# A change to a kernel

A Trainium2 kernel in raw Bass. Each change is traced through the code before it is run; then its result is given, and at the end why.

## The inputs

From the reference program:

~~~python
D_MODEL = 2048
BATCH = 1
SEQ = 256
DEPTH = 2
MIX = D_MODEL
HALF = MIX // 2
HEAD_DIM = 128
N_HEADS = HALF // HEAD_DIM
POOL_WINDOWS = (2, 4, 8, 16)
POOL_GROUPS = len(POOL_WINDOWS)
POOL_GW = HALF // POOL_GROUPS
MOBA_BLOCK = 256
MOBA_TOPK = 3
MOBA_Q_CHUNK = 64
DSA_TOPK_MAX = 256
DSA_IDX_HEADS = 8
DSA_IDX_DIM = 64
DSA_Q_CHUNK = 128
CONV_WIDTH = 31
N_EVEN = (DEPTH + 1) // 2
N_ODD = DEPTH // 2
EVEN_WIDTHS = (HALF, HALF, HALF, HALF, MIX)
EVEN_IN = 4 * HALF + MIX
ODD_WIDTHS = (HALF, HALF, HALF, DSA_IDX_HEADS * DSA_IDX_DIM, DSA_IDX_HEADS, DSA_IDX_DIM, HALF, HALF, MIX)
ODD_IN = 5 * HALF + DSA_IDX_HEADS * DSA_IDX_DIM + DSA_IDX_HEADS + DSA_IDX_DIM + MIX
EPS = 1e-6
NEG_INF = -1e30
kernel_name = 'hybrid_pool_moba_dsa_conformer_trunk'
_drawn_inputs = setup_inputs
def setup_inputs(seed: int = 0) -> dict:
    key = jax.random.key(seed)
    ks = jax.random.split(key, 18)
    f32 = jnp.float32
    def nrm(k, shape, s):
        return jax.random.normal(k, shape, f32) * s
    return {
        'x': nrm(ks[0], (BATCH, SEQ, D_MODEL), 1.0),
        'c': nrm(ks[1], (BATCH, D_MODEL), 1.0),
        'norm_g': 1.0 + nrm(ks[2], (DEPTH, D_MODEL), 0.02),
        'ada_w': nrm(ks[3], (DEPTH, D_MODEL, 3 * D_MODEL), 0.5 * D_MODEL ** -0.5),
        'ada_b': nrm(ks[4], (DEPTH, 3 * D_MODEL), 0.02),
        'w_out': nrm(ks[5], (DEPTH, MIX, D_MODEL), MIX ** -0.5),
        'ev_w_in': nrm(ks[6], (N_EVEN, D_MODEL, EVEN_IN), D_MODEL ** -0.5),
        'pool_w': nrm(ks[7], (N_EVEN, POOL_GROUPS, POOL_GW, POOL_GW), POOL_GW ** -0.5),
        'pool_scale': 1.0 + nrm(ks[8], (N_EVEN, HALF), 0.1),
        'moba_qn': 1.0 + nrm(ks[9], (N_EVEN, HEAD_DIM), 0.02),
        'moba_kn': 1.0 + nrm(ks[10], (N_EVEN, HEAD_DIM), 0.02),
        'od_w_in': nrm(ks[11], (N_ODD, D_MODEL, ODD_IN), D_MODEL ** -0.5),
        'dsa_qn': 1.0 + nrm(ks[12], (N_ODD, HEAD_DIM), 0.02),
        'dsa_kn': 1.0 + nrm(ks[13], (N_ODD, HEAD_DIM), 0.02),
        'conv_w': nrm(ks[14], (N_ODD, CONV_WIDTH, HALF), CONV_WIDTH ** -0.5),
        'conv_b': nrm(ks[15], (N_ODD, HALF), 0.02),
        'conv_ln_g': 1.0 + nrm(ks[16], (N_ODD, HALF), 0.02),
        'conv_ln_b': nrm(ks[17], (N_ODD, HALF), 0.02),
    }
def setup_inputs(seed=0):
    import zlib
    import numpy as np
    out = dict(_drawn_inputs(seed))
    spreads = {}
    factors = {'norm_g': 5.089,
     'ada_b': 2.986,
     'pool_scale': 3.602,
     'moba_qn': 8.0,
     'moba_kn': 8.0,
     'dsa_qn': 8.0,
     'dsa_kn': 8.0,
     'conv_b': 8.0,
     'conv_ln_g': 8.0,
     'conv_ln_b': 8.0}
    for name, (base, spread) in spreads.items():
        noise = np.random.default_rng([zlib.crc32(name.encode()), seed]).standard_normal(out[name].shape)
        drawn = base * np.exp(spread * noise) if base else spread * noise
        out[name] = __import__('jax').numpy.asarray(drawn.astype(out[name].dtype))
    for name, factor in factors.items():
        out[name] = (out[name] * factor).astype(out[name].dtype)
    return out
~~~

## The kernel

This version passes the check below. Parts that the changes do not touch are left out, as marked.

~~~python
from contextlib import ExitStack
import concourse.bass as bass
from concourse import mybir
F32 = mybir.dt.float32
F32R = mybir.dt.float32r
ALU = mybir.AluOpType
ACT = mybir.ActivationFunctionType
AX_X = mybir.AxisListType.X
P = 128
D_MODEL = 2048
SEQ = 256
HALF = D_MODEL // 2
KC = D_MODEL // P
HC = HALF // P
QT = SEQ // P
# ... lines 16 to 21 left out
CONV_WIDTH = 31
PAD = CONV_WIDTH - 1
KEYS = P + SEQ
U0, Q0, V0, G0, O0 = 0, 8, 24, 32, 48
# ... lines 26 to 28 left out
K0, K1 = Q0 + 8, Q1 + 8
# ... lines 30 to 39 left out
WIDE = (12, 8)
UNSPLIT = WIDE[0]
# ... lines 42 to 60 left out
def conv_plan():
    ops = [(2 * m + s, k) for m in range(HC // 2) for k in range(CONV_WIDTH) for s in range(2)]
    plan, n = {}, 0
    for w0, w1, taps in ((72, 86, 7), (86, 94, 8), (94, 98, 3), (98, 101, 8), (101, 102, 4), (102, 104, 7),
                         (104, 106, 4), (106, 110, 6)):
        for w in range(w0, w1):
            plan[w] = ops[n:n + taps]
            assert all(w > max(AB1 + 2 * j + 1, AB1 + WIDE[1] - 1) for j, _ in plan[w])
# ... lines 69 to 71 left out
def build(nc, xT, params, pool_w, w_slabs, ada_units, x1_dram, outT):
    ctx = ExitStack()
    with ctx:
        def sb(name, shape, dt=F32):
            return ctx.enter_context(nc.sbuf_tensor(name, shape, dt))
        def sem(name):
            return ctx.enter_context(nc.semaphore(name))
# ... lines 79 to 87 left out
        X = sb("X", [P, KC, SEQ])
        V = sb("V", [P, QT, HALF])
        Y = sb("Y", [P, HC, SEQ])
        U = sb("U", [P, HC, PAD + SEQ])
# ... lines 92 to 120 left out
        rc = sb("rc", [P, 16])
        psum = [ctx.enter_context(nc.psum_tensor(f"bank{i}", [P, 512], F32)) for i in range(8)]
        Z, S, PT, O, M, XB = psum[0:2], psum[2:4], psum[4], psum[5], psum[6], psum[7]
        squares = SP[:, 0, 0:SEQ]
        VX = V[:].rearrange("p a (b t) -> p (a b) t", t=SEQ)
        KT = X[:, HC:2 * HC, :].rearrange("p a t -> p (a t)").rearrange("p (q n) -> p q n", q=QT)
        PW = V[:].rearrange("p a (b c) -> p (a b) c", c=512).rearrange("p g (k n) -> p g k n", k=2)
        poolA, poolB = (t[:].rearrange("p a b -> p (a b)")[:, 0:2 * (SEQ + 16)].rearrange("p (c t) -> p c t", c=2)
                        for t in (SP, PTs))
        par_in, x_in, pw_in = sem("par_in"), sem("x_in"), sem("pw_in")
        raw_in = [sem(f"raw_in{i}") for i in range(4)]
        y_in = [sem(f"y_in{i}") for i in range(2)]
        ada_in = [sem(f"ada_in{i}") for i in range(8)]
        hi_done = sem("hi_done")
        lo_done = sem("lo_done")
        pe_half = sem("pe_half")
        z_free = [sem(f"z_free{i}") for i in range(2)]
        ada_done = sem("ada_done")
        acc_zero = sem("acc_zero")
        mod_sum = sem("mod_sum")
        half_sum = sem("half_sum")
        mod_done = sem("mod_done")
# ... lines 143 to 148 stand in the diff
        stat_done = sem("stat_done")
        var_ready = sem("var_ready")
        root_done = sem("root_done")
        diag_ready = sem("diag_ready")
        spread = sem("spread")
        rr_ready = sem("rr_ready")
        r_copied = sem("r_copied")
        q_read = sem("q_read")
        s_read = sem("s_read")
        xr_done = sem("xr_done")
        h_done = sem("h_done")
        hhi_done = sem("hhi_done")
        hlo_done = sem("hlo_done")
        qk_stat = sem("qk_stat")
        tanh_done = sem("tanh_done")
        gated = sem("gated")
        ghi_done, glo_done = sem("ghi_done"), sem("glo_done")
        gain_ready = sem("gain_ready")
        xr_in = [sem(f"xr_in{i}") for i in range(4)]
        store = [sem(f"store{i}") for i in range(4)]
        last_store = sem("last_store")
        d_ready, pool_mm, pool_out = sem("d_ready"), sem("pool_mm"), sem("pool_out")
# ... lines 171 to 183 left out
        def run(eng, w0, w1, step):
            with eng.Fori(0, (w1 - w0) // 2) as t:
                step(w0, t)
                step(w0 + 1, t)
            if (w1 - w0) % 2:
                step(w1 - 1, None)
# ... lines 190 to 196 left out
        def unit_at(n):
# ... lines 198 to 202 left out
            return Y[:, 4 * (slot - 6):4 * (slot - 5), :].rearrange("p a t -> p (a t)")
# ... lines 204 to 208 left out
        def x_written(eng, layer, count):
            last = (O0, O1)[layer] + count - 1
            for w in (last - 1, last):
                eng.wait_ge(z_free[w % 2], w // 2 + 2)
# ... lines 213 to 218 left out
        def spare_half(half):
            return Y[:, 4 * half:4 * half + 4, :].rearrange("p a (b n) -> p (a b) n", n=P)
        def load_spare(eng):
            eng.wait_ge(ada_done, FIRST + 4)
            for half in range(2):
                eng.dma_start(spare_half(half), w_slabs[UNSPLIT:UNSPLIT + 1, :, 8 * half:8 * half + 8, :]
                              .rearrange("a p k n -> p (a k) n")).then_inc(y_in[half], 16)
        def load_slab(eng, w, t):
            for half in range(2):
                slot = half_slot(w, half)
                if w == UNSPLIT + 2:
                    eng.wait_ge(pe_half, 2 * (w - 2) + half + 1)
                    eng.sem_inc(raw_in[slot], 16)
                elif w > UNSPLIT:
                    eng.wait_ge(lo_done, 2 * now(w, t) + half + 1)
                    if w == UNSPLIT + 1:
# ... lines 235 to 237 left out
                k0 = K0 if w < V0 else K1
# ... lines 239 to 248 left out
        def _(sp):
            sp.sem_inc(lo_done, 4 + 2 * UNSPLIT)
# ... lines 251 to 274 left out
            load_slab(sp, UNSPLIT - 2, None)
            load_slab(sp, UNSPLIT - 1, None)
            load_spare(sp)
            load_units(*units_at(10), None)
            load_slab(sp, UNSPLIT + 2, None)
            load_slab(sp, UNSPLIT + 1, None)
# ... lines 281 to 285 left out
            for w0, w1 in ((13, 14), (14, 22), (22, 34), (34, 48), (48, 62), (62, 72),
# ... lines 287 to 291 left out
                else:
                    run(sp, w0, w1, step)
            for j in range(KC - 4, KC):
                w = O1 + j
                sp.wait_ge(z_free[w % 2], w // 2 + 2)
# ... lines 297 to 299 left out
        def _(pool):
            n = [0]
            def own(ins):
                n[0] += 1
                ins.then_inc(pool_self, 1)
                pool.wait_ge(pool_self, n[0])
            pool.memset(acc[:, 0, :], 0.0).then_inc(acc_zero, 1)
            pool.memset(acc[:, 1, :], 0.0).then_inc(acc_zero, 1)
            pool.memset(tab[:], 1.0).then_inc(const, 1)
            pool.memset(ones[:], 1.0).then_inc(const, 1)
            own(pool.memset(ident[:], 0.0))
            pool.affine_select(out=ident[:], in_=ident[:], compare_op=ALU.not_equal, fill=1.0, base=0,
                               pattern=[[-1, P]], channel_multiplier=1).then_inc(const, 1)
            pool.memset(U[:, :, 0:PAD], 0.0).then_inc(const, 1)
            pool.iota(rc[:], pattern=[[1, 16]], base=1, channel_multiplier=0,
                      allow_small_or_imprecise_dtypes=True).then_inc(const, 1)
            for c0, c1, q0 in ((0, P, 0), (P, KEYS, P)):
                own(pool.iota(D[:, c0:c1], pattern=[[1, c1 - c0]], base=-q0, channel_multiplier=-1,
                              allow_small_or_imprecise_dtypes=True))
                own(pool.affine_select(out=D[:, c0:c1], in_=D[:, c0:c1], compare_op=ALU.is_ge, fill=-BIG,
                                       base=q0, pattern=[[-1, c1 - c0]], channel_multiplier=1))
# ... lines 321 to 326 stand in the diff
                    a = HC * layer + h
                    if a >= 2:
                        pool.wait_ge(s_added, a - 1)
                    pool.tensor_scalar(DS[:, a % 2, :], mask[:], 2.0 ** -(h + 1), None, ALU.mult)\
                        .then_inc(ds_ready, 1)
            def load_x(layer, m):
                src = xT if layer == 0 else x1_dram
                if m >= 2:
                    pool.wait_ge(pv_done, HC * (layer + 1))
                    out = VX[:, 4 * (m - 2):4 * (m - 1), :]
                elif layer == 0:
                    pool.wait_ge(d_ready, 4)
                    out = U[:, 4 * m:4 * (m + 1), PAD:PAD + SEQ]
                else:
                    pool.wait_ge(ln_out, HC)
                    out = U[:, 4 * m:4 * (m + 1), PAD:PAD + SEQ]
                pool.dma_start(out, src[:, 4 * m:4 * m + 4, :]).then_inc(xr_in[m], 16)
            def add_square(j):
                pool.wait_ge(sq_done, KC + j + 1)
                if j == 0:
                    own(pool.tensor_copy(squares, T[:, 0, :]))
                else:
                    own(pool.tensor_tensor(squares, squares, T[:, j % 2, :], ALU.add))
                pool.sem_inc(stat_done, 1)
            def store_x(layer, m):
                x_written(pool, layer, 4 * (m + 1))
                pool.dma_start((x1_dram if layer == 0 else outT)[:, 4 * m:4 * m + 4, :],
                               X[:, 4 * m:4 * m + 4, :]).then_inc(store[m], 16)
            clear(2)
            clear(3)
# ... lines 357 to 362 stand in the diff
            slopes(0, range(0, 2))
            clear(7)
            slopes(0, range(2, HC))
            load_x(0, 2)
            load_x(0, 3)
            own(pool.memset(PTs[:, 0, :], 0.0))
            for c0, c1, q0 in ((0, P, 0), (P, KEYS, P)):
                pool.affine_select(out=PTs[:, 0, c0:c1], in_=PTs[:, 0, c0:c1], compare_op=ALU.is_ge,
                                   fill=NEG_INF, base=q0, pattern=[[-1, c1 - c0]],
                                   channel_multiplier=1).then_inc(cm_ready, 1)
            clear(8)
            pool.wait_ge(pt_done, HC)
            add_square(0)
            add_square(1)
            clear(9)
            for m in range(3):
                for j in range(4 * m + 2, 4 * m + 6):
                    add_square(j)
                store_x(0, m)
            clear(10)
            store_x(0, 3)
            clear(11)
            pool.wait_ge(z_free[KW1 % 2], KW1 // 2 + 2)
# ... lines 386 to 399 left out
        def _(act):
            act.sem_inc(pe_half, 4)
            act.sem_inc(hi_done, 2 * UNSPLIT)
            n = [0]
            def own(ins):
                n[0] += 1
                ins.then_inc(act_seq, 1)
                act.wait_ge(act_seq, n[0])
            def hi(w, t, halves=(0, 1)):
                for half in halves:
                    slot = half_slot(w, half)
                    if w == UNSPLIT:
# ... lines 412 to 415 left out
                    if w >= UNSPLIT + 2:
# ... lines 417 to 444 left out
            def evict_qk(w, t, q0, kind, layer):
# ... lines 446 to 449 left out
                act.activation(T[:, w % 2, :], Z[w % 2][:, 0:SEQ], ACT.Square).then_inc(z_free[w % 2], 1)
            def evict_k(w, k0):
                pair = (w - k0) // 2
                if (w - k0) % 2:
# ... lines 454 to 457 left out
                    if pair:
                        b = (k0 + pair - 1) % 2
                        act.wait_ge(z_free[b], (k0 + 1 - b) // 2 + 1 + 2 * ((pair - 1) // 2 + 1))
# ... lines 461 to 464 left out
                    ins.then_inc(z_free[(k0 + pair) % 2], 2)
            def evict_v(w, v0, layer):
                pair = (w - v0) // 2
                if (w - v0) % 2:
                    product(w, None)
                    act.activation(V[:, :, 2 * P * pair:2 * P * (pair + 1)],
                                   Z[(v0 + pair) % 2][:].rearrange("p (a b) -> p a b", a=QT), ACT.Copy)\
                       .then_inc(z_free[(v0 + pair) % 2], 2)
# ... lines 473 to 516 left out
            def pool_evict(g):
                act.wait_ge(pool_mm, g + 1)
                for o in range(2):
                    j = 2 * g + o
                    act.activation(Y[:, j, :], PT[:, o * SEQ:(o + 1) * SEQ], ACT.Copy,
                                   scale=par[:, C_PSC + j:C_PSC + j + 1]).then_inc(pool_out, 1)
# ... lines 523 to 526 left out
            for l in range(2):
                own(act.activation(qgain[:, l:l + 1], par[:, C_QK + 2 * l:C_QK + 2 * l + 1], ACT.Copy,
# ... lines 529 to 542 left out
            for c0, c1, slabs in ((0, 2, (2,)), (2, 4, (3, 4)), (4, 8, (5, 6)), (8, 10, (7,)), (10, 12, (8, 9))):
                full_h(range(c0, c1))
                for w in slabs:
                    load_slab(act, w, None)
            full_h(range(12, 14))
            full_h(range(14, 16))
            hi(12, None)
            act.wait_ge(pe_half, 2 * WIDE[0] + 4)
            act.wait_ge(hlo_done, KC)
            for s in range(8):
                read = act.activation(U[:, s, PAD:PAD + SEQ], wide(s), ACT.Copy)
                if s < 4:
                    read.then_inc(z_free[s // 2], 3)
                else:
                    read.then_inc(s_read, 1)
                if s == 1:
                    hi(13, None)
            for i in range(4):
                act.activation(X[:, i, :], wide(8 + i), ACT.Copy, scale=qgain[:, 0:1])
                act.activation((T, SG)[i // 2][:, i % 2, :], wide(8 + i), ACT.Square).then_inc(q_read, 1)
            hi(14, None)
            act.wait_ge(qk_stat, 4)
# ... lines 565 to 577 stand in the diff
                    evict_v(w, V0, 0)
# ... lines 579 to 585 stand in the diff
                    round_gated(w - 1, None, G0, 0)
            step_g(37, None, G0, 0)
            run(act, 38, O0, lambda w, t: step_g(w, t, G0, 0))
            def square_new(j, t):
                w = O0 + j
                act.wait_ge(z_free[w % 2], bank_uses(w, t) + 2)
                act.wait_ge(stat_done, KC + now(j, t) - 1)
                act.activation(T[:, j % 2, :], flat(X[:, bass.ds(now(j, t), 1), :]), ACT.Square)\
                   .then_inc(sq_done, 1)
            def step_o0(w, t):
                hi(w + AHEAD, t, (0,))
                square_new(w - O0 - 1, t)
                hi(w + AHEAD, t, (1,))
            round_gated(O0 - 1, None, G0, 0)
            hi(O0 + AHEAD, None)
            step_o0(49, None)
            run(act, 50, AB1 - 2, step_o0)
            step_o0(AB1 - 2, None)
            hi(AB1 + 1, None, (0,))
            square_new(KC - 2, None)
            warm(ACT.Sqrt)
# ... lines 607 to 618 left out
            def step_ab(w, t):
# ... lines 620 to 622 left out
                if w % 2 == 0:
                    if t is not None or pair > 0:
                        act.wait_ge(u_done, pair if t is None else pair + t)
                    act.activation(T[:, 0, :], Z[0][:, 0:SEQ], ACT.Copy, scale=0.5).then_inc(z_free[0], 1)
                else:
                    act.activation(T[:, 1, :], Z[1][:, 0:SEQ], ACT.Tanh, scale=0.5).then_inc(z_free[1], 1)
# ... lines 629 to 631 left out
            act.wait_ge(pe_half, 2 * (AB1 + WIDE[1]) + 4)
            for pair in range(4):
# ... lines 634 to 636 left out
                for out, s, func in ((half_a, 2 * pair, ACT.Copy), (tanh_b, 2 * pair + 1, ACT.Tanh)):
                    read = act.activation(out, wide(s), func, scale=0.5)
                    if pair < 2:
                        read.then_inc(z_free[pair], 2)
                    else:
                        read.then_inc(s_read, 1)
# ... lines 643 to 645 left out
            run(act, 74, QI1, step_ab)
            def step_qi(w, t):
                hi(w + AHEAD, t)
                product(w, t)
                act.activation(QI[:, bass.ds(now(w, t) - QI1, 1), :].rearrange("p a t -> p (a t)"),
                               Z[w % 2][:, 0:SEQ], ACT.Copy).then_inc(z_free[w % 2], 1)
            run(act, QI1, KW1, step_qi)
            hi(KW1 + AHEAD, None)
            product(KW1, None)
            act.activation(KW[:], Z[KW1 % 2][:, 0:SEQ], ACT.Copy).then_inc(z_free[KW1 % 2], 1)
# ... lines 656 to 671 left out
            def normed(chunks):
                for j in chunks:
                    act.wait_ge(ln_mul, j + 1)
                    act.activation(U[:, j, 0:SEQ], Y[:, j, :], ACT.Tanh, bias=lnh[:, HC + j:HC + j + 1],
                                   scale=lnh[:, j:j + 1])
                    act.activation(Y[:, j, :], Y[:, j, :], ACT.Identity,
                                   bias=par[:, C_LB + j:C_LB + j + 1],
                                   scale=par[:, C_LG + j:C_LG + j + 1]).then_inc(ln_act, 1)
            for w in range(V1, 117):
# ... lines 681 to 692 left out
                if w == 111:
                    act.wait_ge(ln_sub, 1)
                    act.activation(U[:, :, 0:SEQ], Y[:], ACT.Square).then_inc(ln_sq, 1)
# ... lines 696 to 700 left out
            run(act, 119, O1, lambda w, t: step_g(w, t, G1, 1))
            round_gated(O1 - 1, None, G1, 1)
            hi(O1 + AHEAD, None)
            run(act, O1 + 1, N_SLABS - AHEAD, lambda w, t: hi(w + AHEAD, t))
        @block.tensor
        def _(pe):
            for b in range(2):
                pe.sem_inc(z_free[b], 1)
# ... lines 709 to 712 left out
            def slab(w, t, ahi, alo, gated_last=None, between=None):
                out = Z[w % 2][:, 0:SEQ]
                pe.wait_ge(z_free[w % 2], bank_uses(w, t) + 1)
                for half in range(2):
                    s = half_slot(w, half)
                    pe.wait_ge(lo_done, 2 * now(w, t) + half + 1 + 4)
# ... lines 719 to 728 left out
            def slab_both(w, t, gated_last=None, between=None):
                out = Z[w % 2]
                pe.wait_ge(z_free[w % 2], bank_uses(w, t) + 1)
                for half in range(2):
                    s = half_slot(w, half)
                    pe.wait_ge(lo_done, 2 * now(w, t) + half + 1 + 4)
# ... lines 735 to 749 left out
            def wide_chunk(layer, w0, c):
                count = WIDE[layer]
                pe.wait_ge(hhi_done, KC * layer + c + 1)
                for s in range(count):
                    half, k = (count * c + s) // 8, (count * c + s) % 8
                    slot = half_slot(w0, half)
                    if s == 0 or k == 0:
                        pe.wait_ge(lo_done, 2 * w0 + half + 1 + 4)
# ... lines 758 to 767 left out
            def unsplit_chunk(c):
                pe.wait_ge(h_done, c + 1)
                for s in range(WIDE[0]):
                    half, k = (WIDE[0] * c + s) // 8, (WIDE[0] * c + s) % 8
# ... lines 772 to 811 left out
            def qk_stats(w, t, q0):
                pe.wait_ge(z_free[w % 2], bank_uses(w, t) + 2)
# ... lines 814 to 817 left out
            def pool_product(g):
                if g == 0:
                    pe.wait_ge(pw_in, 16)
                pe.wait_ge(d_ready, g + 1)
                if g:
                    pe.wait_ge(pool_out, 2 * g)
                for o in range(2):
                    for k in range(2):
                        ins = mm(PT[:, o * SEQ:(o + 1) * SEQ], PW[:, g, k, o * P:(o + 1) * P],
                                 Y[:, 2 * g + k, :], start=(k == 0), stop=(k == 1))
                ins.then_inc(pool_mm, 1)
            def slab_v(w, v0, keys=False):
# ... lines 830 to 832 left out
                if not second:
                    pe.wait_ge(z_free[b], (v0 + 1 - b) // 2 + 1 + 2 * (pair // 2))
                for half in range(2):
                    s = half_slot(w, half)
                    pe.wait_ge(lo_done, 2 * w + half + 1 + 4)
# ... lines 838 to 853 left out
            def attend(layer, v0, w):
# ... lines 855 to 863 left out
                if 0 <= i < HC:
                    a = HC * layer + i
                    pe.wait_ge(kmul, a + 1)
                    if i == 0:
                        pe.wait_ge(s_read, 4 * (layer + 1))
# ... lines 869 to 885 left out
                if 0 <= i - 2 < HC:
# ... lines 887 to 889 left out
                    pe.wait_ge(z_free[b], (v0 + 1 - b) // 2 + 1 + 2 * (h // 4 + 1))
# ... lines 891 to 896 left out
            def logits(hh):
                c, p0 = hh // 2, IDX_DIM * (hh % 2)
                keys = KW if p0 == 0 else KI
                if hh == 0:
                    pe.wait_ge(z_free[KW1 % 2], KW1 // 2 + 2)
                    pe.wait_ge(s_read, 8)
# ... lines 903 to 933 left out
                unsplit_chunk(c)
            unsplit_chunk(12)
            unsplit_chunk(13)
            pe.wait_ge(ada_done, UNITS * 4 + 4)
            for j in range(4, HC):
                reduce_part(3, j)
            keep_warm(6, M)
            unsplit_chunk(14)
            unsplit_chunk(15)
            def slab_stat(q0):
                def step(w, t):
                    slab_h(w, t)
                    qk_stats(w - 1, t, q0)
                return step
            slab_h(12, None)
            for i in range(4):
                pe.wait_ge(q_read, i + 1)
                for q in range(QT):
                    ins = mm(M[:, q * KC + i:q * KC + i + 1], (T, SG)[i // 2][:, i % 2, q * P:(q + 1) * P],
                             ones[:, 0:1], start=True, stop=True)
                ins.then_inc(qk_stat, 1)
# ... lines 955 to 968 stand in the diff
                if w == V0 + 4:
                    reduce_piece(5)
                if w < G0:
# ... lines 972 to 979 stand in the diff
            run(pe, 43, O0, slab_h)
            pe.wait_ge(glo_done, KC - 2)
            slab(48, None, ghi, glo, KC)
            slab_g(49, None)
            slab(50, None, ghi, glo, between=with_piece(7))
            run(pe, 51, AB1, slab_g)
            pe.wait_ge(stat_done, 2 * KC - 2)
            by_token(M, squares, True, False)
            x_stat(2 * KC - 2)
            for j in range(4):
                reduce_part(8, j)
            x_stat(2 * KC - 1)
            for j in range(4, HC):
                reduce_part(8, j)
            keep_warm(4)
            spread_token(1)
            keep_warm(6)
            pe.wait_ge(s_added, HC)
            for c in range(KC):
                if c == 2 * GROUP:
                    reduce_piece(9)
                wide_chunk(1, AB1, c)
            run(pe, AB1 + WIDE[1], KW1, slab_h)
            slab_h(KW1, None)
            slab_h(85, None)
            pe.wait_ge(z_free[KW1 % 2], KW1 // 2 + 2)
# ... lines 1006 to 1016 left out
            for w in range(V1, 117):
                if w < G1:
                    slab_v(w, V1)
                elif w == 113:
                    pe.wait_ge(ln_sq, 1)
                    slab(w, None, hhi, hlo, between=lambda c: c < HC and
                         by_token(XB, U[:, c, 0:SEQ], c == 0, c == HC - 1))
# ... lines 1024 to 1027 left out
                if w == 110:
                    pe.wait_ge(conv_seq, N_TAPS)
                    for j in range(HC):
                        ins = mm(XB[:, 0:SEQ], ones[:], Y[:, j, :], start=(j == 0), stop=(j == HC - 1))
# ... lines 1032 to 1034 left out
            run(pe, 117, 124, slab_h)
# ... lines 1036 to 1038 left out
            run(pe, 126, 133, slab_both)
            slab_both(133, None, between=with_piece(11))
            run(pe, 134, N_SLABS, slab_both)
        @block.vector
        def _(dve):
            n = [0]
            def seq(ins):
                n[0] += 1
                ins.then_inc(dve_seq, 1)
            def settle():
                dve.wait_ge(dve_seq, n[0])
            def lo(w, t, halves=(0, 1)):
                for half in halves:
                    s = half_slot(w, half)
                    dve.wait_ge(hi_done, 2 * now(w, t) + half + 1)
                    source = spare_half(half) if w == UNSPLIT else raw[:, s]
                    dve.tensor_tensor(wlo[:, s], source, whi[:, s].bitcast(F32), ALU.subtract)\
                        .then_inc(lo_done, 1)
            def add_units(first, count, t):
                for u in range(count):
# ... lines 1059 to 1063 left out
                    dve.scalar_tensor_tensor(acc[:, p % 2, :], unit_at(first + u), cact[:, bass.ds(k, 1)],
                                             acc[:, p % 2, :], ALU.mult, ALU.add).then_inc(ada_done, 1)
# ... lines 1066 to 1071 left out
            def half_units(first, count):
                for unit in range(first, first + count):
# ... lines 1074 to 1078 left out
                    seq(dve.scalar_tensor_tensor(out, unit_at(unit)[:, 0:half], cact[:, k:k + 1], out,
                                                 ALU.mult, ALU.add))
                    settle()
                    dve.scalar_tensor_tensor(out, unit_at(unit)[:, half:], cact[:, k + 1:k + 2], out,
                                             ALU.mult, ALU.add).then_inc(ada_done, 1)
            def keep_cols(p, c0, c1):
                return dve.tensor_tensor(mod[:, p * HC + c0:p * HC + c1], O[:, c0:c1],
                                         par[:, C_ADAB + p * HC + c0:C_ADAB + p * HC + c1], ALU.add)
# ... lines 1087 to 1089 left out
            def gain_cols(layer, g, h0, h1):
# ... lines 1091 to 1095 left out
                return dve.scalar_tensor_tensor(out, scales, 1.0, gain, ALU.add, ALU.mult)
# ... lines 1097 to 1099 left out
            def rsqrt(i, cols, src, count, keys=None):
                a, s, r, y = (st[:, k, 0:cols] for k in (0, 1, 2, 3))
                if keys is not None:
                    parts = a.rearrange("p (q n) -> p q n", q=QT)
                    seq(dve.tensor_scalar(parts[:, :, HC:KC], keys, 1.0 / count, EPS, ALU.mult, ALU.add))
                    a, src = parts[:, :, 0:HC], src.rearrange("p (q n) -> p q n", q=QT)[:, :, 0:HC]
                    settle()
                dve.tensor_scalar(a, src, 1.0 / count, EPS, ALU.mult, ALU.add).then_inc(var_ready, 1)
                a = st[:, 0, 0:cols]
                dve.wait_ge(root_done, i + 1)
                seq(dve.reciprocal(r, s))
                settle()
                seq(dve.tensor_tensor(y, r, r, ALU.mult))
                settle()
                seq(dve.scalar_tensor_tensor(st[:, 4, 0:cols], y, -0.5, a, ALU.mult, ALU.mult))
                settle()
                seq(dve.scalar_tensor_tensor(rr[:, 0:cols], st[:, 4, 0:cols], 1.5, r, ALU.add, ALU.mult))
                settle()
            def token_diag():
                for q in range(QT):
                    ins = dve.tensor_scalar(KD[:, q, :], ident[:], rr[:, q:q + 1], None, ALU.mult)
                ins.then_inc(diag_ready, 1)
            def norm_x(layer, j):
# ... lines 1123 to 1127 left out
                dve.scalar_tensor_tensor(X[:, j, :], X[:, j, :], hgain[:, j:j + 1], factors,
                                         ALU.mult, ALU.mult).then_inc(xr_done, 1)
            def lower_h(layer, j):
# ... lines 1131 to 1133 left out
                if layer == 0:
                    dve.tensor_tensor(hlo[:, j, :], X[:, j, :], hhi[:, j, :].bitcast(F32), ALU.subtract)\
                       .then_inc(hlo_done, 1)
                    return
                dve.scalar_tensor_tensor(hlo[:, j, :], X[:, j, :], mod[:, col:col + 1],
                                         hhi[:, j, :].bitcast(F32), ALU.add, ALU.subtract).then_inc(hlo_done, 1)
# ... lines 1140 to 1145 left out
            def gate(w, t, g0, layer):
                i = KC * layer + now(w, t) - g0
                half, j = (w - g0) // HC, now(w, t) - g0 - HC * ((w - g0) // HC)
                src = (Y, X)[half] if layer == 0 else (X, Y)[half]
                factor = 0.25 if (layer == 1 and half == 1) else 0.5
                dve.wait_ge(tanh_done, i + 1)
                dve.scalar_tensor_tensor(SG[:, w % 2, :], T[:, w % 2, :], 1.0, Z[w % 2][:, 0:SEQ],
                                         ALU.add, ALU.mult).then_inc(z_free[w % 2], 1)
                if src is X and t is None:
                    dve.wait_ge(o_copied, i + 1 - HC * (1 + layer) if layer == 0 else HC + (w - g0) + 1)
                dve.wait_ge(z_free[w % 2], bank_uses(w, t) + 2)
                dve.scalar_tensor_tensor(SG[:, w % 2, :], flat(src[:, bass.ds(j, 1), :]), factor,
                                         SG[:, w % 2, :], ALU.mult, ALU.mult).then_inc(gated, 1)
            def split_gated(w, t, g0, layer):
                c = now(w, t) - g0
                dve.wait_ge(ghi_done, KC * layer + c + 1)
                dve.tensor_tensor(flat(glo[:, bass.ds(c, 1), :]), SG[:, w % 2, :],
                                  flat(ghi[:, bass.ds(c, 1), :]).bitcast(F32), ALU.subtract)\
                    .then_inc(glo_done, 1)
            def add_x(w, t, o0, layer):
                j = now(w, t) - o0
                second, seg = (w - o0) // HC, (w - o0) % HC
                dve.wait_ge(pe_half, 2 * now(w, t) + 2 + 4)
                gcol = GATE[layer] * HC
                seg = seg if t is None else seg + 2 * t
                x = VX[:, bass.ds(seg, 1), :] if second else U[:, bass.ds(seg, 1), PAD:PAD + SEQ]
                out, factor = flat(X[:, bass.ds(j, 1), :]), mod[:, bass.ds(gcol + j, 1)]
                if layer == 1:
                    seq(dve.scalar_tensor_tensor(out, Z[w % 2][:, 0:SEQ], factor, flat(x), ALU.mult, ALU.add))
                    settle()
                    dve.scalar_tensor_tensor(out, Z[w % 2][:, SEQ:2 * SEQ], factor, out,
                                             ALU.mult, ALU.add).then_inc(z_free[w % 2], 1)
# ... lines 1178 to 1208 stand in the diff
                    dve.wait_ge(kb_done, a + 1)
                    dve.tensor_scalar(KT[:, :, (i + 1) * P:(i + 2) * P],
                                      M[:, 0:SEQ].rearrange("p (q n) -> p q n", q=QT),
                                      par[:, C_QK + 2 * layer + 1:C_QK + 2 * layer + 2], None,
                                      ALU.mult).then_inc(kmul, 1)
                if 0 <= i < HC:
                    a = HC * layer + i
                    dve.wait_ge(scored, a + 1)
                    dve.wait_ge(ds_ready, a + 1)
                    if a >= 2:
                        dve.wait_ge(pt_done, a - 1)
                    for q, (c0, c1) in enumerate(((0, P), (P, KEYS))):
                        ins = dve.scalar_tensor_tensor(SP[:, a % 2, c0:c1], S[a % 2][:, c0:c1],
                                                       rr[:, KC * q + i:KC * q + i + 1], DS[:, a % 2, c0:c1],
                                                       ALU.mult, ALU.add)
                        if q:
                            ins.then_inc(s_added, 1)
                        else:
                            seq(ins)
                if 0 <= i < HC:
                    settle()
                    dve.wait_ge(s_added, a0(layer, i) + 1)
                    for q, (c0, c1) in enumerate(((0, P), (P, KEYS))):
# ... lines 1232 to 1235 left out
                        else:
                            seq(ins)
            def a0(layer, i):
                return HC * layer + i
            def divide(layer, i):
                if 0 <= i < HC:
                    a = HC * layer + i
                    dve.wait_ge(exp_done, 2 * (a + 1))
                    seq(dve.reciprocal(rl[:, i % 2, :], ls[:, i % 2, :]))
                    settle()
                    for q, (c0, c1) in enumerate(((0, P), (P, KEYS))):
                        ins = dve.tensor_scalar(SP[:, i % 2, c0:c1], SP[:, i % 2, c0:c1], rl[:, i % 2, q:q + 1],
                                                None, ALU.mult)
                        ins.then_inc(p_scaled, 1)
            plan = conv_plan()
            taps = [0]
            def conv(w):
                for j, k in plan.get(w, ()):
                    wcol = C_CW + j * CONV_WIDTH + k
                    if k == 0:
                        dve.wait_ge(u_done, max(4, j + 1))
                        ins = dve.tensor_scalar(Y[:, j, :], U[:, j, 0:SEQ], par[:, wcol:wcol + 1],
                                                par[:, C_CB + j:C_CB + j + 1], ALU.mult, ALU.add)
                    else:
                        dve.wait_ge(conv_seq, taps[0] - 1)
                        ins = dve.scalar_tensor_tensor(Y[:, j, :], U[:, j, k:k + SEQ], par[:, wcol:wcol + 1],
                                                       Y[:, j, :], ALU.mult, ALU.add)
                    ins.then_inc(conv_seq, 1)
                    taps[0] += 1
            dve.wait_ge(cexp, 1)
            seq(dve.tensor_scalar(ctmp[:], ctmp[:], 1.0, None, ALU.add))
            settle()
            seq(dve.reciprocal(ctmp[:], ctmp[:]))
# ... lines 1269 to 1275 stand in the diff
                seq(keep_cols(p, 0, 4))
                settle()
                seq(gain_cols(0, p, 0, 1))
                settle()
                norm_x(0, GROUP * p)
                norm_x(0, GROUP * p + 1)
            def second_half(p):
                keep_piece(p, first=4)
                make_gain(0, p, h0=1)
                norm_x(0, GROUP * p + 2)
                norm_x(0, GROUP * p + 3)
            def whole(p):
                keep_piece(p)
                make_gain(0, p)
                for j in range(GROUP * p, GROUP * (p + 1)):
                    norm_x(0, j)
            dve.wait_ge(acc_zero, 1)
            add_units(0, 16, None)
            dve.wait_ge(stat_done, KC)
            rsqrt(0, QT, M[:, 0:QT], D_MODEL)
            token_diag()
# ... lines 1297 to 1304 left out
            half_units(2 * UNITS + 1, 7)
            half_units(2 * UNITS + 8, 1)
            first_half(2)
            half_units(2 * UNITS + 9, 7)
            dve.wait_ge(acc_zero, 4)
            half_units(48, 1)
            second_half(2)
            half_units(49, 7)
            half_units(56, 1)
            for j in range(6):
                lower_h(0, j)
            first_half(3)
            half_units(57, 7)
            second_half(3)
            for j in range(6, 14):
                lower_h(0, j)
            lower_h(0, 14)
            lower_h(0, 15)
            def plain(w, t):
                lo(w + AHEAD, t, (0,))
                units(w, t)
                lo(w + AHEAD, t, (1,))
# ... lines 1327 to 1343 stand in the diff
            keep_piece(4)
            run(dve, 22, V0, plain)
            def attention_step(w, v0, g0, layer, more=None):
                i = w - v0 - 3
                lo(w + AHEAD, None, (0,))
                divide(layer, i - 1)
                if w == v0:
                    dve.wait_ge(qk_stat, HC * (layer + 1))
                    for b in range(2):
                        dve.wait_ge(z_free[b], (v0 + 1 - b) // 2 + 1)
                    rsqrt(2 * layer + 1, 2 * KC, M[:, 0:2 * KC], P, ksum[:])
                    dve.sem_inc(rr_ready, 1)
                attend(layer, i)
                units(w, None)
                lo(w + AHEAD, None, (1,))
                if w > g0:
                    split_gated(w - 1, None, g0, layer)
                if w >= g0:
                    gate(w, None, g0, layer)
            for w in range(V0, G0 + 5):
                if w == V0 + 5:
                    keep_piece(5)
                attention_step(w, V0, G0, 0)
            def step_g(g0, layer):
                def step(w, t):
                    plain(w, t)
# ... lines 1370 to 1395 left out
            run(dve, 52, 56, step_o(O0, 0))
# ... lines 1397 to 1403 left out
            run(dve, 60, 62, step_o(O0, 0))
# ... lines 1405 to 1435 left out
            def conv_silu(w):
                for j in range(2 * (w - 116), 2 * (w - 115)):
                    dve.wait_ge(ln_act, j + 1)
                    dve.scalar_tensor_tensor(Y[:, j, :], U[:, j, 0:SEQ], 1.0, Y[:, j, :],
                                             ALU.add, ALU.mult).then_inc(ln_out, 1)
# ... lines 1441 to 1443 left out
            for pair in range(4):
                half_a, tanh_b = (T, SG)[pair % 2][:, 0, :], (T, SG)[pair % 2][:, 1, :]
                if pair < 2:
                    dve.wait_ge(z_free[pair], (AB1 + WIDE[1]) // 2 + 1)
                else:
                    dve.wait_ge(s_read, 4 + 2 * (pair - 1))
                dve.scalar_tensor_tensor(U[:, pair, PAD:PAD + SEQ], tanh_b, 1.0, half_a,
                                         ALU.add, ALU.mult).then_inc(u_done, 1)
            lo(73, None)
            def second_layer_step(w):
                if w < V1:
                    plain(w, None)
                else:
                    attention_step(w, V1, G1, 1)
            for w in range(AB1 + WIDE[1], 117):
                if w == 111:
                    dve.wait_ge(mean_mm, 1)
                    for j in range(HC):
                        seq(dve.scalar_tensor_tensor(Y[:, j, :], XB[:, 0:SEQ], -1.0 / HALF, Y[:, j, :],
                                                     ALU.mult, ALU.add))
                    settle()
# ... lines 1465 to 1469 left out
                if w == 115:
                    dve.wait_ge(spread, 3)
                    for j in range(HC):
                        dve.tensor_tensor(Y[:, j, :], Y[:, j, :], XB[:, 0:SEQ], ALU.mult).then_inc(ln_mul, 1)
# ... lines 1474 to 1476 left out
                if w < QI1 and w % 2:
                    j = (w - AB1) // 2
                    dve.wait_ge(z_free[1], w // 2 + 2)
                    dve.wait_ge(z_free[0], w // 2 + 2)
                    dve.scalar_tensor_tensor(U[:, j, PAD:PAD + SEQ], T[:, 1, :], 1.0, T[:, 0, :],
                                             ALU.add, ALU.mult).then_inc(u_done, 1)
                conv(w)
                if w == 85:
                    dve.wait_ge(wt_done, 1)
                    seq(dve.tensor_scalar(wi[:], XB[:, 0:SEQ].rearrange("p (a b) -> p a b", a=QT)
                                          [:, :, IDX_DIM:IDX_DIM + IDX_HEADS],
                                          float(IDX_HEADS) ** -0.5, None, ALU.mult))
                    settle()
                if 86 <= w < 94:
# ... lines 1491 to 1496 left out
                    for q, (c0, c1) in enumerate(((0, P), (P, KEYS))):
                        dve.scalar_tensor_tensor(PTs[:, 0, c0:c1], SP[:, hh % 2, c0:c1], wi[:, q, hh:hh + 1],
                                                 PTs[:, 0, c0:c1], ALU.mult, ALU.add).then_inc(score, 1)
                if 94 <= w < 98:
                    if w == 94:
                        dve.wait_ge(score, 2 * IDX_HEADS)
                    for r in range(2):
                        for q, (c0, c1) in enumerate(((0, P), (P, KEYS))):
                            seq(dve.max(m8[:, q, :], PTs[:, r, c0:c1]))
                        settle()
                        for q, (c0, c1) in enumerate(((0, P), (P, KEYS))):
                            seq(dve.match_replace(PTs[:, 1 - r, c0:c1], m8[:, q, :], PTs[:, r, c0:c1], -3e38))
                        settle()
                if w == 98:
                    seq(dve.tensor_scalar(MK[:], PTs[:, 0, :], -2e38, -BIG, ALU.is_ge, ALU.mult))
                    settle()
                    dve.tensor_tensor(MK[:], MK[:], D[:], ALU.add).then_inc(mask_ready, 1)
            for w in range(117, O1):
                plain(w, None)
# ... lines 1516 to 1538 left out
def kernel(**inputs):
# ... lines 1540 to 1564 left out
    w_slabs = np.concatenate([wide(w_slabs[:WIDE[0]]), w_slabs[WIDE[0]:V0], by_token(w_slabs[V0:G0]), w_slabs[G0:AB1],
                              wide(w_slabs[AB1:AB1 + WIDE[1]]), w_slabs[AB1 + WIDE[1]:V1], by_token(w_slabs[V1:G1]),
# ... lines 1567 to 1601 left out
~~~

## The check

Each version is built for the chip and then run in the instruction-level simulator with its race detector on. The run must end, and the outputs must be finite and agree with the reference within bounds. A version can fail by a data race, a semaphore race, a deadlock, NaN or inf, wrong values, a read of memory that it has not written, or a refusal by the build. The simulator fills memory that was never written with NaN and refuses most reads of bytes that still belong to an earlier tile.

## Change 1, to the kernel above

~~~diff
--- before.py
+++ after.py
@@ -143,6 +143,7 @@
         cexp = sem("cexp")
         const = sem("const")
         pool_self = sem("pool_self")
+        rc_ready = sem("rc_ready")
         dve_seq = sem("dve_seq")
         act_seq = sem("act_seq")
         sq_done = sem("sq_done")
@@ -321,6 +322,25 @@
             def clear(piece):
                 pool.wait_ge(mod_sum, piece - 1)
                 pool.memset(acc[:, piece % 2, :], 0.0).then_inc(acc_zero, 1)
+            def pool_branch(g):
+                win = 2 ** (g + 1)
+                u = U[:, 2 * g:2 * g + 2, PAD - 16:PAD + SEQ]
+                src, s, bufs = u, 1, (poolA, poolB)
+                if g < 2:
+                    pool.wait_ge(z_free[g], WIDE[0] // 2 + 1)
+                else:
+                    pool.wait_ge(s_read, 4)
+                for lev in range(g + 1):
+                    dst = bufs[lev % 2]
+                    n0 = s if lev == 0 else 2 * s - 1
+                    own(pool.tensor_tensor(dst[:, :, n0:SEQ + 16], src[:, :, n0:SEQ + 16],
+                                           src[:, :, n0 - s:SEQ + 16 - s], ALU.add))
+                    src, s = dst, 2 * s
+                d = Y[:, 2 * g:2 * g + 2, :]
+                own(pool.tensor_scalar(d, src[:, :, 16:], 1.0 / win, None, ALU.mult))
+                for c in range(2):
+                    own(pool.tensor_tensor(d[:, c, 0:win], src[:, c, 16:16 + win], rc[:, 0:win], ALU.mult))
+                pool.tensor_tensor(d, d, u[:, :, 16:], ALU.subtract).then_inc(d_ready, 1)
             def slopes(layer, heads=range(HC)):
                 mask = D if layer == 0 else MK
                 for h in heads:
@@ -357,6 +377,9 @@
             clear(4)
             clear(5)
             pool.dma_start(PW, pool_w).then_inc(pw_in, 16)
+            pool.wait_ge(rc_ready, 1)
+            for g in range(4):
+                pool_branch(g)
             clear(6)
             load_x(0, 0)
             load_x(0, 1)
@@ -565,13 +588,12 @@
             evict_qk(12, None, Q0, "q", 0)
             step_qk(13, None, Q0, "q", 0)
             step_qk(14, None, Q0, "q", 0)
-            pool_evict(0)
             step_qk(15, None, Q0, "q", 0)
             for w in range(K0, V0):
                 hi(w + AHEAD, None)
                 evict_k(w, K0)
-                if w < K0 + 2:
-                    pool_evict(w - K0 + 1)
+                if (w - K0) % 2 == 1:
+                    pool_evict((w - K0) // 2)
             for w in range(V0, G0 + 5):
                 hi(w + AHEAD, None)
                 if w < G0:
@@ -579,7 +601,6 @@
                 else:
                     tanh_gate(w, None, G0, 0)
                 if w == V0:
-                    pool_evict(3)
                     root(1, 2 * KC)
                 attend(0, w - V0 - 3)
                 if w > G0:
@@ -955,14 +976,13 @@
             slab_h(13, None)
             qk_stats(12, None, Q0)
             slab_stat(Q0)(14, None)
-            pool_product(0)
             slab_stat(Q0)(15, None)
             for w in range(K0, V0):
                 slab_v(w, K0, keys=True)
                 if w == K0:
                     qk_stats(w - 1, None, Q0)
-                if w < K0 + 2:
-                    pool_product(w - K0 + 1)
+                if (w - K0) % 2 == 0:
+                    pool_product((w - K0) // 2)
                 if w == 20:
                     reduce_piece(4)
             for w in range(V0, G0 + 5):
@@ -972,8 +992,6 @@
                     slab_v(w, V0)
                 else:
                     slab_h(w, None)
-                if w == V0:
-                    pool_product(3)
                 attend(0, V0, w)
             run(pe, 37, 42, slab_h)
             slab(42, None, hhi, hlo, between=with_piece(6))
@@ -1178,31 +1196,6 @@
                     return
                 dve.scalar_tensor_tensor(out, Z[w % 2][:, 0:SEQ], factor, flat(x),
                                          ALU.mult, ALU.add).then_inc(z_free[w % 2], 1)
-            def pool_branch(g):
-                win = 2 ** (g + 1)
-                u = U[:, 2 * g:2 * g + 2, PAD - 16:PAD + SEQ]
-                src, s, bufs = u, 1, (poolA, poolB)
-                for lev in range(g + 1):
-                    dst = bufs[lev % 2]
-                    seq(dve.tensor_tensor(dst[:, :, s:SEQ + 16] if lev == 0 else dst[:, :, 2 * s - 1:SEQ + 16],
-                                          src[:, :, s:SEQ + 16] if lev == 0 else src[:, :, 2 * s - 1:SEQ + 16],
-                                          src[:, :, 0:SEQ + 16 - s] if lev == 0 else
-                                          src[:, :, s - 1:SEQ + 16 - s], ALU.add))
-                    settle()
-                    src, s = dst, 2 * s
-                d = Y[:, 2 * g:2 * g + 2, :]
-                seq(dve.scalar_tensor_tensor(d, src[:, :, 16:], 1.0 / win, u[:, :, 16:], ALU.mult, ALU.subtract))
-                settle()
-                for c in range(2):
-                    seq(dve.tensor_tensor(src[:, c, 16:16 + win], src[:, c, 16:16 + win], rc[:, 0:win], ALU.mult))
-                settle()
-                for c in range(2):
-                    ins = dve.tensor_tensor(d[:, c, 0:win], src[:, c, 16:16 + win], u[:, c, 16:16 + win],
-                                            ALU.subtract)
-                    if c:
-                        ins.then_inc(d_ready, 1)
-                    else:
-                        seq(ins)
             def attend(layer, i):
                 if 0 <= i + 1 < HC:
                     a = HC * layer + i + 1
@@ -1269,7 +1262,7 @@
             settle()
             seq(dve.tensor_tensor(cact[:], ctmp[:], par[:, C_C:C_C + KC], ALU.mult))
             dve.wait_ge(const, 5)
-            seq(dve.reciprocal(rc[:], rc[:]))
+            dve.reciprocal(rc[:], rc[:]).then_inc(rc_ready, 1)
             settle()
             def first_half(p):
                 dve.wait_ge(half_sum, (2, 3).index(p) + 1)
@@ -1327,17 +1320,8 @@
             plain(10, None)
             plain(11, None)
             plain(12, None)
-            dve.wait_ge(z_free[0], WIDE[0] // 2 + 1)
-            pool_branch(0)
             plain(13, None)
-            dve.wait_ge(z_free[1], WIDE[0] // 2 + 1)
-            pool_branch(1)
-            run(dve, 14, 16, plain)
-            plain(16, None)
-            dve.wait_ge(s_read, 4)
-            pool_branch(2)
-            plain(17, None)
-            pool_branch(3)
+            run(dve, 14, 18, plain)
             dve.wait_ge(acc_zero, 6)
             run(dve, 18, 20, plain)
             run(dve, 20, 22, plain)
~~~

### Trace

1. The hunks in order.
 - New semaphore `rc_ready`.
 - `pool_branch(g)` appears on the Pool queue: reads `U`, `rc`; writes `poolA`/`poolB` (inside `SP`, `PTs`) and `Y[:, 2g:2g+2]`; increments `pool_self`, `d_ready`; waits `z_free[g]` or `s_read`.
 - Pool calls it four times after the `PW` DMA, behind `rc_ready`, before `clear(6)`.
 - ACT: `pool_evict(0..3)` move to w = 17, 19, 21, 23.
 - PE: `pool_product(0..3)` move to w = 16, 18, 20, 22, bank `PT`.
 - DVE: the old `pool_branch` is removed, the reciprocal of `rc` increments `rc_ready`, and the calls and their waits after `plain(12)` go.

2. `rc` and the padding of `U`. Pool's `const` increments are `tab`, `ones`, the ident select, the `U` memset and the iota: five. DVE does `dve.wait_ge(const, 5)`, then the reciprocal with `.then_inc(rc_ready, 1)`, and Pool waits for 1. So Pool's reads of both `rc` and `U[:, :, 0:PAD]` come after their writers completed. The `settle()` behind the reciprocal no longer covers it, but the printed later users of `rc` are on Pool. This pair is ordered.

3. Window arithmetic, g = 3, win 16. The starts n0 are 1, 3, 7, 15; the shifted reads start at 0, 1, 3, 7. Each level reads from the column where the previous level began writing, so no unwritten column is read. The last op reads columns 16 to 271, 256 wide. For the first `win` outputs, `src * rc` is sum/(t+1), then `d - u`. For g = 0 there is one level, n0 = 1, and the result is in `poolA`. Each step that feeds the next is wrapped in `own`, which waits for completion, so the Trainium skill's warning that the Pool cores are not a barrier for each other is met. The operands are SBUF only, which Pool may touch. Values are right if the inputs are.

4. `U` data. `z_free` starts at 1 (`pe.sem_inc(z_free[b], 1)`). ACT's evictions give 3 for s = 0 and 1 on `z_free[0]`, and 3 for s = 2 and 3 on `z_free[1]`: 7 = 12//2 + 1, the value waited for. s = 4..7 give `s_read` 4. All `U` slices are present when read.

5. Do the scratch areas clash with DVE's scores? `poolA` takes 544 of the 768 floats of `SP`, both halves. DVE's `attend` writes `SP[:, a % 2]` after `ds_ready >= a + 1`, and those increments are in `slopes`, behind `load_x(0, 0)`, which waits `d_ready >= 4`. Ordered through Pool's own queue. ACT's later `PTs` use follows that chain.

6. Deadlock? Before the branches Pool needs mod_sum up to 4 (`clear(5)`), which piece 3's reduction, ahead of `unsplit_chunk(14)`, appears to supply. DVE's `acc_zero` 6 is met by two initial memsets plus clears 2..5. PE at w = 16 needs `d_ready` 1, which needs ACT's eviction of s = 0 and 1, issued before any K slab. `pool_product(1)` at w = 18 needs `pool_out` 2, from ACT at w = 17, whose `pool_mm` 1 came at 16. The last, at 22, needs 6, from ACT at 21. No cycle in the printed lines. `V` is overwritten by `evict_v` only after ACT passed `pool_mm` 4, so `PW` is finished with too.

7. Destination `Y`. What else lives there? `load_spare` puts slab 12 into `spare_half(half)`, which is `Y[:, 0:4]` and `Y[:, 4:8]`. Two engines read it: ACT in `hi(12)`, and DVE in `lo`: `source = spare_half(half) if w == UNSPLIT else raw[:, s]`, feeding `dve.tensor_tensor(wlo[:, s], source, ...)`.

8. Where is `lo(12)`? `plain(w)` does `lo(w + AHEAD, ...)`. The value of `AHEAD` is left out, but ACT issues `hi(12)`, `hi(13)`, `hi(14)` explicitly before `step_qk(13)`, and the K loop starts with `hi(16 + AHEAD)` after three q steps 13..15; hence 15, 16, 17 and AHEAD = 2. So `plain(10)` holds `lo(12)`: half 0, then `units(10)`, then half 1. By the diff's line numbers, `plain(10)` follows directly on the definition of `plain`, after `lower_h(0, 15)`.

9. What did the removed block supply? The old `pool_branch(0)` came after `plain(12)` on DVE itself, so `lo(12)` preceded the writes to `Y` on the same queue. The new Pool call has only `pool.wait_ge(z_free[0], 7)` for this.

10. Does `z_free[0] >= 7` imply `lo(12)` has completed? ACT runs `hi(12)`, waits `pe_half` 28, waits `hlo_done` 16, reads `wide(0)` and `wide(1)`, and increments. `pe_half` starts at 4 and the wide group adds 24; that is the unsplit group of slabs 0..11, and `slab_h(12)`, the first user of slab 12, comes after `unsplit_chunk(15)`. `hlo_done` 16 comes from `lower_h(0, 15)`, issued on DVE before `plain(10)`. Neither needs `lo_done` for slab 12.

11. Could another wait close it? `rc_ready` and `mod_sum` 4 are earlier still. `hi(13)` is issued after s == 1's increment, so whatever it waits for cannot delay `z_free[0]` reaching 7. `pool_self` counts only Pool's work. Nothing in Pool's prefix refers to `lo_done`.

12. Concretely: after `hlo_done` = 16, DVE begins `lo(12, half 0)`, reading `Y[:, 0:4]`. In parallel ACT does two 256-column copies and raises `z_free[0]` to 7; Pool does one add and then writes `Y[:, 0:2]` with `own(pool.tensor_scalar(d, ...))`. DVE may well read first in time, yet no semaphore chain connects the read to the write. g = 1 repeats it on `Y[:, 2:4]`. For g = 2 and 3 against half 1, the hidden waits of `hi(13)` matter; g = 0 is enough.

13. ACT's own `hi(12)` reads precede its `z_free` increments on a strict FIFO queue and are not the concern.

14. Weighing. The arithmetic, the bank `PT` turns and the scratch reuse hold up. The move to another engine loses the `settle()` that stood on DVE between `lo(12)` and the first write to `Y`, which leaves an unordered read/write pair on every schedule. The forecast is a report by the race detector; wrong low parts of slab 12 would follow only if Pool really overtook.

Verdict before the run: it fails with a data race (chance of passing: 7 in 100).

### Result

The version failed with a data race.

~~~text
RaceCondition: Single-core race (core 0)
WRITE(Y) without proper synchronization with prior op READ(Y) which is DVE instruction #152, but this WRITE is only synchronized with DVE instructions through #151.
Prior Instruction I-8907 : DVE TensorTensor wait:S[hi_done]>=25 out=[dt.float32r@wlo_set:[[4096, 128], [1, 1024]]] in=[dt.float32@Y_set:[[2048, 128], [1, 1024]], dt.float32@whi_set:[[4096, 128], [1, 1024]]] op=AluOpType.subtract  update:S[lo_done]++1
Current Instruction I-1054 :  PL TensorScalarPtr wait:S[pool_self]>=6 out=[dt.float32@Y_set:[[2048, 128], [1, 512]]] in=[dt.float32@SP_set+16:[[768, 128], [272, 2], [1, 256]], 0.5] op0=AluOpType.mult reverse0=False op1=AluOpType.bypass reverse1=False apply_transpose=False is_tensor_scalar_addr=False is_scalar_tensor_tensor=False is_tensor_tensor_scan=False negate_second_output=False  update:S[pool_self]++1
~~~

## Trying a fix

Steps 7 to 12 found it: instruction #152, waiting `hi_done` 25 = 2·12 + 0 + 1, is `lo(12)`'s half 0 reading `Y`; Pool's write at `pool_self` 6 is branch 0's `tensor_scalar`. The repair needs `lo_done` 29 for half 0, 30 for half 1.

~~~diff
--- before.py
+++ after.py
@@ -337,4 +337,5 @@
                                            src[:, :, n0 - s:SEQ + 16 - s], ALU.add))
                     src, s = dst, 2 * s
+                pool.wait_ge(lo_done, 2 * UNSPLIT + g // 2 + 1 + 4)
                 d = Y[:, 2 * g:2 * g + 2, :]
                 own(pool.tensor_scalar(d, src[:, :, 16:], 1.0 / win, None, ALU.mult))
~~~

`lo_done` starts at 4 + 24 = 28, so 29 and 30 mark the two subtractions of slab 12; branches 0 and 1 write half 0, branches 2 and 3 half 1. Later increments follow on DVE's queue. DVE reaches both without the branches: its `acc_zero` 6 comes from clears 2 to 5, ahead of them. The residual risk is a left-out wait in `units` or a second race that the first one hid, in the scratch areas or bank `PT`. Chance of passing: 84 in 100.

The patched version passed the check.

The run confirms that waiting on `lo_done` for the slab 12 reads removes the reported race and that the moved work then passes; the patched version was not run on a chip. It cures the fault with one wait in each of the four branches, at 29 for the first two and at 30 for the last two, and gives up only Pool's freedom to write `Y` before those reads. The forecast's "`acc_zero` 6 comes from clears 2 to 5" omits the two initial memsets, and DVE's printed wait for 6 stands after `lo(12)` in its queue, so it cannot hold back `lo_done` 29 or 30.

## Why change 1 failed

In the passing kernel `pool_branch(0)` followed `plain(12)` on DVE itself, and its `settle()` ahead of the first write to `Y` waited for a DVE instruction issued after the read, which covered the read. On Pool, no wait of the failing version stood for it.

The deciding rule, from the message and the Trainium skill's architecture overview, is that engines run in parallel and only semaphores order them. A chip has the same hazard; whether Pool really overtakes the read is a matter of timing and was not run.

The trace in hindsight. The forecast before the first run was right, and steps 8 to 12 decided it. Step 12's "g = 1 repeats it" rested on left-out lines: g = 1 waits for `z_free[1]`, which ACT raises at s = 2 and 3, after `hi(13)` in its queue, so the left-out waits of `hi(13)` had to be looked at for g = 1 as for g = 2 and 3, and the message shows g = 0 alone. Step 8 inferred AHEAD = 2 from the hi sequence; the reported `hi_done` 25 names slab 12 whatever AHEAD is, so it does not test that value. Step 6's "appears to supply" for `mod_sum` and step 10's count of 24 on `pe_half` rested on left-out lines. The patched version's pass shows that, with the new wait, the moved products and evictions neither deadlock nor give wrong values in the simulator.

To carry over. When a block moves to another engine, list the accesses that clash with its own reads and writes and that its old queue kept before or after it. For each one ahead of it, here the read of `Y`, check that some wait of the block depends on the completion of that access, directly or through a chain of waits. An increment by an earlier instruction on that engine does not show it. For each one behind it, check that the access waits for the block in the same way.
